# A change to a kernel

A Trainium2 kernel in raw Bass. Each change is traced through the code before it is run; then its result is given, and at the end why.

## The inputs

From the reference program:

~~~python
D_MODEL = 1024
BATCH = 1
SEQ = 512
DEPTH = 2
GRID_W = 64
CTX_LEN = 256
HEAD_DIM = 64
NA_HEADS = 4
NA_ROWS = 8
NA_COLS = 16
MLA_HEADS = 4
MLA_Q_LORA = 256
MLA_KV_LORA = 192
MLA_NOPE = 64
MLA_ROPE = 32
MLA_V = 64
SG_GROUPS = 4
SG_CHUNK = 128
SG_WIDTH = 256
GQA_HEADS = 4
GQA_KV_HEADS = 2
N_BRANCH = 4
BRANCH_WIDTH = 256
FFN_DIM = 2816
CONV_WIDTH = 3
Q_BLOCK = 128
ROPE_THETA = 10000.0
EPS = 1e-6
NEG_INF = -1e30
NA_IN = 3 * NA_HEADS * HEAD_DIM
MLA_IN = MLA_Q_LORA + MLA_KV_LORA + MLA_ROPE
SG_IN = 2 * SG_WIDTH
GQA_IN = (GQA_HEADS + 2 * GQA_KV_HEADS) * HEAD_DIM
IN_WIDTH = NA_IN + MLA_IN + SG_IN + GQA_IN
kernel_name = "hybrid_natten_mla_gmlp_gqa_diffusion_block"
~~~

The reference program's inputs, by name, type and shape:

~~~text
x: float32 [1, 512, 1024]
c: float32 [1, 1024]
ctx: float32 [1, 256, 1024]
c_ctx: float32 [1024]
w_ada: float32 [2, 1024, 6144]
b_ada: float32 [2, 6144]
w_in: float32 [2, 1024, 2272]
na_q_norm: float32 [2, 64]
na_k_norm: float32 [2, 64]
na_rpb: float32 [2, 4, 15, 31]
mla_cq_norm: float32 [2, 256]
mla_ckv_norm: float32 [2, 192]
mla_w_uq: float32 [2, 256, 384]
mla_w_ukv: float32 [2, 192, 512]
mla_q_norm: float32 [2, 96]
mla_k_norm: float32 [2, 96]
sg_v_norm: float32 [2, 256]
sg_w_s: float32 [2, 4, 128, 128]
sg_b_s: float32 [2, 4, 128]
gqa_q_norm: float32 [2, 64]
gqa_k_norm: float32 [2, 64]
w_branch: float32 [2, 4, 256, 1024]
w_gate: float32 [2, 4, 1024, 1024]
b_gate: float32 [2, 4, 1024]
w_out: float32 [2, 1024, 1024]
w_up: float32 [2, 1024, 5632]
conv_w: float32 [2, 3, 5632]
conv_b: float32 [2, 5632]
w_down: float32 [2, 2816, 1024]
~~~

## The kernel

This version passes the check below. Parts that the changes do not touch are left out, as marked.

~~~python
from contextlib import ExitStack
import concourse.bass as bass
from concourse import mybir
F32 = mybir.dt.float32
F32R = mybir.dt.float32r
ALU = mybir.AluOpType
ACT = mybir.ActivationFunctionType
AX = mybir.AxisListType
P = 128
D = 1024
KT = D // P
SEQ, CTX = 512, 256
T = SEQ + CTX
# ... lines 14 to 22 left out
EPS = 1e-6
# ... lines 24 to 30 left out
ADA_T = 6 * KT
ADA_1 = 2 * KT
ADA_SLOTS = 7
C_NAQ, C_NAK, C_GQ, C_GK, C_MQ, C_MK, C_CQ, C_CKV, C_BG = 0, 1, 2, 3, 4, 5, 6, 8, 10
C_W0, C_W1, C_W2, C_CB = (C_BG + NBR * KT + 2 * FFN_T * i for i in range(4))
N_PAR = C_CB + 2 * FFN_T
# ... lines 37 to 40 left out
ROT_MLA = [(i // 16) * 16 + (i + 8) % 16 for i in range(32)]
ROT_GQA = [(i + 16) % 32 for i in range(32)]
SIGNALS = """
w_hi w_lo block_done sub_gemm phase_pe phase_act phase_dve
# ... lines 45 to 51 stand in the diff
up_lin up_tap up_conv up_act up_mul up_hi up_lo down_add""".split()
class Base:
    def __init__(self):
        self.v = {}
    def __getitem__(self, name):
        return self.v.get(name, 0)
    def advance(self, **counts):
        for name, n in counts.items():
            self.v[name] = self.v.get(name, 0) + n
def width(l):
    return T if l < DEPTH - 1 else SEQ
def mod_tiles(l):
    return (ADA_T, 2) if l < DEPTH - 1 else (ADA_T - ADA_1, 1)
def segs(w):
    return [(0, SEQ), (SEQ, CTX)] if w == T else [(0, SEQ)]
def tasks(kind, l):
    out = []
    for h in range(NHEAD):
        for j in range(SEQ // P):
            if kind == "na":
                k0, n, tc = NA_WIN[j]
                out.append((h, j * P, [(k0, n), (SEQ, CTX)], tc))
            else:
                out.append((h, j * P, [(0, SEQ), (SEQ, CTX)], None))
        if width(l) == T:
            for j in range(CTX // P):
                out.append((h, SEQ + j * P, [(SEQ, CTX)], None))
    return out
class Item:
    def __init__(self, to, src, rows, w, gain, idx=0, rope=None, z=None):
        self.to, self.src, self.rows, self.w, self.gain, self.idx, self.rope = to, src, rows, w, gain, idx, rope
        self.z = len(src) if z is None else z
def items(kind, l):
    w = width(l)
    if kind == "mla":
        return ([Item("cq", [(0, 0, P, M_256), (1, 0, P, M_256)], (0, P), w, C_CQ),
                 Item("ckv", [(2, 0, P, M_192), (3, 0, HD, M_192)], (0, P), T, C_CKV),
                 Item("kr", [(3, 64, 96, M_MLA)], (64, 96), T, C_MK, rope=2)]
                + [Item("mq", [(4 + h, 0, P, M_MLA)], (0, P), w, C_MQ, h, rope=2) for h in range(NHEAD)]
                + [Item("mk", [(8 + h, 0, HD, M_64)], (0, HD), T, C_MK, h) for h in range(NHEAD)])
    if kind == "na":
        return ([Item("nq", [(t, 0, P, M_64)], (0, P), w, C_NAQ, t, z=len(segs(w))) for t in range(2)]
                + [Item("nk", [(2 + t, 0, P, M_64)], (0, P), T, C_NAK, t, z=2) for t in range(2)])
    return ([Item("gq", [(t, 0, P, M_64)], (0, P), w, C_GQ, t, rope=0) for t in range(2)]
            + [Item("gk", [(2, 0, P, M_64)], (0, P), T, C_GK, 0, rope=0)])
def tile_widths(kind, l):
    w = width(l)
    return {"mla": [w, w, T, T] + [w] * 4 + [T] * 4, "na": [w, w, T, T], "gs": [w, w, T]}[kind]
def events(kind):
    g, s = (lambda t: ("gemm", t)), (lambda i: ("stat", i))
    if kind == "mla":
# ... lines 103 to 106 left out
    return [g(0), g(1), s(0), g(2), s(1), s(2)]
def block_of(kind, t):
    if kind == "mla" and t >= 4:
        return (4, t == 7) if t < 8 else (5, False)
# ... lines 111 to 119 stand in the diff
    n = len(ts)
# ... lines 121 to 127 stand in the diff
    return dict(up_lin=2 * n, up_tap=(2 * len(segs(w)) - 1) * 2 * n, up_conv=2 * n, up_act=n, up_mul=n, up_hi=n,
                up_lo=n)
def hybrid_backbone_kernel(nc, x_in, cc_in, cb_in, w_ada, w_mod, w_all, par, sg_gain, sg_ws, sg_bs, bias_na, mask_na,
                           adab_in, mats_in, rope_in, out):
    x_spill = nc.dram_tensor("x_spill", (P, KT * T), F32, kind="Internal").ap()
    es = ExitStack()
    with es:
# ... lines 135 to 138 left out
        XY = sb("XY", [P, KT * T])
        H_hi, H_lo = sb("H_hi", [P, KT, T], F32R), sb("H_lo", [P, KT, T], F32R)
        F_hi, F_lo = sb("F_hi", [P, KT, T], F32R), sb("F_lo", [P, KT, T], F32R)
# ... lines 142 to 144 left out
        TM = sb("TM", [P, 5, T])
        PAR, MOD = sb("PAR", [P, N_PAR]), sb("MOD", [P, 2, ADA_T + ADA_1])
# ... lines 147 to 149 left out
        ROPE = sb("ROPE", [P, 4, SEQ])
        SM = sb("SM", [P, 64])
        PS = es.enter_context(nc.psum_tensor("PS", [P, 4096], F32))
        X3 = XY[:, :].rearrange("p (k t) -> p k t", k=KT)
        TAB = XY[:, 0:NHEAD * NAW].rearrange("p (h n) -> p h n", h=NHEAD)
        MASK = XY[:, NHEAD * NAW:(NHEAD + 1) * NAW]
# ... lines 156 to 162 stand in the diff
        NQ, NK, NV = ra(0, 2, T), ra(1536, 2, T), ra(3072, 6, 256)
        GQ, GK, GV = ra(0, 2, T), ra(1536, 1, T), ra(2304, 6, P)
        SV, SU = ra(3072, 6, 256), ra(4608, 2, T)
        BR, SIG = ra(0, NBR, T), ra(3072, 2, T)
        UA, UG = ra(0, 2, T), ra(1536, 2, T)
        ADA_W = [RA[:, BW * i:BW * (i + 1)] for i in range(ADA_SLOTS)]
        TMF = TM[:, :, :].rearrange("p a t -> p (a t)")
# ... lines 170 to 173 left out
        def pair(i, w=T):
            return PS[:, 1024 * i:1024 * i + w]
        def bank(i):
            return PS[:, 512 * i:512 * i + 512]
        def colmajor(ap):
            return ap.rearrange("p (c r) -> p r c", c=GRID_W)
        def rowmajor(ap):
            return ap.rearrange("p (r c) -> p r c", c=GRID_W)
        EPSB = SM[:, 63:64]
        def hcm(f, k):
            if k < 6:
                return f[:, 4:8, :].rearrange("p a t -> p (a t)")[:, SEQ * k:SEQ * (k + 1)]
            return f[:, 0:2, :].rearrange("p a t -> p (a t)")[:, SEQ * (k - 6):SEQ * (k - 5)]
        def f_store(f, ft, o0, q0, kind):
            if kind == "na" and q0 < SEQ:
                return f[o0:o0 + HD, ft, 0:SEQ].rearrange("p (r c) -> p c r", c=GRID_W)[:, q0 // 8:q0 // 8 + 16, :]
            return f[o0:o0 + HD, ft, q0:q0 + P]
        def ps_out(j, o0, q0, kind):
            o = bank(6 + j % 2)[o0:o0 + HD, 0:P]
            return o.rearrange("p (c r) -> p c r", r=8) if kind == "na" and q0 < SEQ else o
        def operands(kind, h):
            if kind == "mla":
                return MQ[0:MLA_K, h, :], MK[0:MLA_K, h, :], MV, HD * h, HD * (h % 2), 2 + h // 2
# ... lines 197 to 201 left out
        def dest(it):
            r0, r1 = it.rows
            if it.to in ("cq", "ckv"):
                return TT
# ... lines 206 to 211 stand in the diff
        mod_loaded = [sem("mod_loaded0"), sem("mod_loaded1")]
        cb_loaded = [sem("cb_loaded_latent"), sem("cb_loaded_context")]
        block = es.enter_context(nc.Block())
        def wait(eng, name, value):
            if not isinstance(value, int) or value > 0:
                eng.wait_ge(S[name], value)
        def begin(eng, n, *others):
            for o in others:
                wait(eng, "phase_" + o, n)
# ... lines 221 to 230 left out
        def _(sp):
# ... lines 232 to 238 left out
            for j in range(ADA_1):
# ... lines 240 to 242 left out
                if j == 3:
                    sp.dma_start(XY[:, :], x_in).then_inc(S["x_loaded"], 16)
# ... lines 245 to 248 left out
                    load(i * 2 + u, u)
            sp.wait_ge(S["phase_dve"], PHASES * DEPTH)
            sp.dma_start(out, X3[:, :, 0:SEQ]).then_inc(S["out_stored"], 16)
# ... lines 252 to 257 stand in the diff
            def modulation(l):
                n, streams = mod_tiles(l)
                for q in range(2):
# ... lines 261 to 266 left out
            pool.dma_start(PAR[:, :], par[0]).then_inc(S["par_loaded"], 16)
            pool.dma_start(MT[:, :, :], mats_in).then_inc(S["const_loaded"], 16)
            pool.dma_start(ROPE[:, :, :], rope_in).then_inc(S["const_loaded"], 16)
            for l in range(DEPTH):
                p0 = PHASES * l
                if l:
                    begin(pool, p0, "pe", "act", "dve")
                    pool.dma_start(PAR[:, :], par[l]).then_inc(S["par_loaded"], 16)
                    pool.dma_start(x_spill, XY[:, :]).then_inc(S["x_spilled"], 16)
                pool.dma_start(SGG[:, :], sg_gain[l]).then_inc(S["sg_loaded"], 16)
                pool.dma_start(SGW[:, :, :], sg_ws[l]).then_inc(S["sg_loaded"], 16)
                pool.dma_start(SGB[:, :, :], sg_bs[l]).then_inc(S["sg_loaded"], 16)
                if l:
                    pool.wait_ge(S["x_spilled"], 16)
# ... lines 281 to 288 stand in the diff
                modulation(l)
                begin(pool, p0 + PH_MERGE + 1, "act", "dve")
                pool.dma_start(XY[:, :], x_in if l == 0 else x_spill).then_inc(S["x_reloaded"], 16)
        @block.tensor
        def _(pe):
# ... lines 294 to 300 left out
            def gemm(pi, w, slot, terms):
                n = len(terms)
                for k, (c, r, m, hi, lo) in enumerate(terms):
                    for q, (x, y) in enumerate(((W_hi, hi), (W_hi, lo), (W_lo, hi))):
                        for s0, sn in segs(w):
                            ins = mm(pair(pi)[0:m, s0:s0 + sn], x[0:r, slot, c:c + m], y[0:r, s0:s0 + sn],
                                     k == 0 and q == 0, k == n - 1 and q == 2)
                return ins
            def f_terms(cols, first, rows=(P, P), m=P):
                return [(c, rows[k % 2], m, F_hi[:, first + k, :], F_lo[:, first + k, :]) for k, c in enumerate(cols)]
            H_TERMS = [(P * k, P, P, H_hi[:, k, :], H_lo[:, k, :]) for k in range(KT)]
# ... lines 312 to 320 left out
            def norm(ph, w):
                begin(pe, ph, "act", "dve")
                for k in range(KT):
                    pe.wait_ge(S["sq"], base["sq"] + k + 1)
                    for s0, sn in segs(w):
                        ins = mm(pair(3)[:, s0:s0 + sn], MT[:, M_ONE, :], SQ[k % 2][:, s0:s0 + sn],
                                 k == 0, k == KT - 1)
                    ins.then_inc(S["ss"], 1)
                base.advance(**norm_counts())
            def statistic(its, i):
# ... lines 331 to 337 stand in the diff
                        ins = mm(pair(3)[o0:o1, s0:s0 + sn], MT[r0:r1, mat, o0:o1],
                                 SQ[(c + q) % 2][r0:r1, s0:s0 + sn], q == 0, q == len(it.src) - 1)
                ins.then_inc(S["ss"], 1)
            def in_phase(kind, l, ph):
                begin(pe, ph, "act", "dve")
                its, b0 = items(kind, l), done[0]
                widths = tile_widths(kind, l)
                for what, t in events(kind):
                    if what == "stat":
                        statistic(its, t)
                        continue
                    if t >= 3:
                        i = max(n for n, x in enumerate(its) if any(s[0] == t - 3 for s in x.src))
                        pe.wait_ge(S["in_zn"], base["in_zn"] + sum(x.z for x in its[:i + 1]))
# ... lines 352 to 354 left out
                    if kind == "mla" and t >= 8:
                        pe.wait_ge(S["in_lo"], base["in_lo"] + 4)
                        terms = f_terms([HD * (t - 8), 256 + HD * (t - 8)], 6, (P, HD), HD)
                    elif kind == "mla" and t >= 4:
                        pe.wait_ge(S["in_lo"], base["in_lo"] + 2)
# ... lines 360 to 363 left out
                if kind == "na":
                    pe.wait_ge(S["h_perm"], base["h_perm"] + 2 * KT)
                pe.wait_ge(S["in_zn"], base["in_zn"] + sum(x.z for x in its))
# ... lines 367 to 370 left out
                else:
                    first, n_blocks, kg, nv, x_hi, x_lo = 3, 4, 2, 384, H_hi, H_lo
                for g in range(n_blocks):
                    b = b0 + first + g
                    have_block(b)
                    for tb in range(T // P):
                        for kk in range(kg):
                            k = g * kg + kk
                            r, c, kf = P, nv * kk, k
                            if kind == "mla":
                                r, c, kf = (P, HD)[k], 512 + 256 * k, 6 + k
                            if kind == "na" and tb < SEQ // P:
# ... lines 383 to 392 left out
                if kind == "gs":
                    pe.wait_ge(S["tok_copy"], base["tok_copy"] + 2)
                    for t in range(2):
                        b = done[0]
                        have_block(b)
                        gemm(t, width(l), b % 2, H_TERMS).then_inc(S["block_done"], 1)
                        done[0] += 1
# ... lines 400 to 405 stand in the diff
                    wait(pe, "s_exp", base["s_exp"] + j - 1 if j >= 2 else 0)
                    q, k, *_ = operands(kind, h)
                    c = 0
                    for k0, n in keys:
                        a = 0
                        while a < n:
                            m = min(n - a, 512 - (c + a) % 512)
                            ins = mm(pair(j % 2)[:, c + a:c + a + m], q[:, q0:q0 + P], k[:, k0 + a:k0 + a + m],
# ... lines 414 to 417 left out
                def transposes(j):
                    pe.wait_ge(S["s_norm"], base["s_norm"] + j + 1)
                    wait(pe, "s_pt", base["s_pt"] + j)
                    for t in range(sum(n for _, n in ts[j][2]) // P):
                        ins = nc.tensor.transpose(pair(2)[:, P * t:P * t + P], PB[j % 2][:, P * t:P * t + P],
                                                  MT[:, M_ID, :])
                    ins.then_inc(S["s_tr"], 1)
                def values(j):
                    h, q0, keys, _ = ts[j]
                    pe.wait_ge(S["s_pt"], base["s_pt"] + j + 1)
                    wait(pe, "s_lo", base["s_lo"] + j - 1 if j >= 2 else 0)
# ... lines 429 to 456 left out
            def merge(l, ph):
                begin(pe, ph, "act", "dve")
                w, b0 = width(l), done[0]
                def body(i, _):
                    for u in range(2):
                        b = b0 + (NBR + 1) * u
                        have_block(i * 10 + b)
                        for r in range(NBR):
                            wait(pe, "br_copy", i * 8 + (base["br_copy"] + NBR * u + r - 1))
                            gemm(2 + r % 2, w, b % 2, f_terms([256 * r, 256 * r + P], 2 * r)).then_inc(
                                S["sub_gemm" if r < NBR - 1 else "block_done"], 1)
                        for r in range(NBR):
                            b += 1
                            have_block(i * 10 + b)
                            wait(pe, "gate_sig", i * 8 + (base["gate_sig"] + NBR * u + r - 1))
# ... lines 472 to 475 left out
            def out_tiles(w, k_tiles, free):
                b0 = done[0]
                def body(i, _):
                    for u in range(2):
                        have_block(i * 2 + (b0 + u))
                        wait(pe, free, i * 2 + (base[free] + u - 1))
# ... lines 482 to 486 left out
            def ffn(l, ph):
                w = width(l)
                for g, n in enumerate(GROUPS):
                    begin(pe, ph + 2 * g, "act", "dve")
                    b0 = done[0]
                    def body(i, _):
                        for u in range(4):
                            have_block(i * 4 + (b0 + u))
                            wait(pe, "up_conv", i * 4 + (base["up_conv"] + u - 3))
# ... lines 496 to 503 left out
            pe.wait_ge(S["const_loaded"], 32)
# ... lines 505 to 528 left out
        def _(act):
            base = Base()
            done = [0]
            def op(o, i, func, **kw):
                return nc.scalar.activation(o, i, func, **kw)
# ... lines 534 to 540 left out
            def norm(ph, w, sc, sh):
                begin(act, ph, "pe", "dve")
                for k in range(KT):
                    if k >= 2:
# ... lines 545 to 554 stand in the diff
                    for c, (s0, sn) in enumerate(segs(w)):
                        ins = op(v[:, s0:s0 + sn], SQ[k % 2][:, s0:s0 + sn], ACT.Identity,
                                 scale=MOD[:, c, sc + k:sc + k + 1], bias=MOD[:, c, sh + k:sh + k + 1])
                    ins.then_inc(S["norm_v"], 1)
                    act.wait_ge(S["norm_v"], base["norm_v"] + k + 1)
                    op(H_hi[:, k, 0:w], v[:, 0:w], ACT.Copy).then_inc(S["norm_hi"], 1)
                base.advance(**norm_counts())
            def in_phase(kind, l, ph):
                begin(act, ph, "pe", "dve")
                its, b0 = items(kind, l), done[0]
                n_hi = 0
                for what, t in events(kind):
                    if what == "gemm":
                        bk, is_last = block_of(kind, t)
                        if is_last:
                            used(0, 0, b0 + bk)
                        else:
                            act.wait_ge(S["sub_gemm"], base["sub_gemm"] + (t - 4 if t < 8 else t - 5) + 1)
                        for i, it in enumerate(its):
                            if it.src[-1][0] != t:
                                continue
                            c = sum(len(x.src) for x in its[:i])
                            for q, (tile, r0, r1, _) in enumerate(it.src):
                                n, before = c + q - 2, 0
                                for m, x in enumerate(its):
                                    n -= len(x.src)
# ... lines 581 to 583 left out
                                if c + q >= 2:
                                    act.wait_ge(S["ss"], base["ss"] + before)
                                op(SQ[(c + q) % 2][r0:r1, 0:it.w], pair(tile % 3)[r0:r1, 0:it.w], ACT.Square
                                   ).then_inc(S["sq"], 1)
                        continue
# ... lines 589 to 604 stand in the diff
                for g in range(n_blocks):
                    used(0, 0, b0 + first + g)
                done[0] = b0 + first + n_blocks
                if kind == "gs":
                    op(GV[:, :, :], BANKS[:, :, 0:P], ACT.Copy).then_inc(S["tok_copy"], 1)
                    op(SV[:, :, :], BANKS[:, :, P:P + 256], ACT.Gelu_apprx_tanh).then_inc(S["tok_copy"], 1)
                    for t in range(2):
                        used(0, 0, done[0])
                        op(SU[:, t, 0:width(l)], pair(t, width(l)), ACT.Gelu_apprx_tanh).then_inc(S["sg_u"], 1)
                        done[0] += 1
                else:
                    op((MV if kind == "mla" else NV)[:, :, :], BANKS[:, :, 0:256], ACT.Copy).then_inc(S["tok_copy"], 1)
                base.advance(**in_counts(kind, l))
            def attention(kind, l, ph):
                begin(act, ph, "pe", "dve")
                ts = tasks(kind, l)
                scale = MLA_K ** -0.5 if kind == "mla" else HD ** -0.5
                def exp(j):
                    n = sum(x[1] for x in ts[j][2])
# ... lines 624 to 626 left out
                    op(PB[j % 2][:, 0:n], pair(j % 2, n), ACT.Exp, scale=scale, bias=SM[:, 36 + j % 4:37 + j % 4],
# ... lines 628 to 633 left out
                def copy_pt(j):
                    n = sum(x[1] for x in ts[j][2])
                    act.wait_ge(S["s_tr"], base["s_tr"] + j + 1)
                    wait(act, "s_pv", base["s_pv"] + j - 1 if j >= 2 else 0)
                    op(PT[j % 2][:, 0:n], pair(2, n), ACT.Copy).then_inc(S["s_pt"], 1)
# ... lines 639 to 648 left out
            def gating(l, ph):
                begin(act, ph, "pe", "dve")
                n_ch = width(l) // P
                for n in range(n_ch):
                    op(TM[:, n // 3, 256 * (n % 3):256 * (n % 3) + 256], SV[:, n, :], ACT.Square, accum_out=SM[:, n:n + 1]).then_inc(S["sg_sq"], 1)
# ... lines 654 to 657 left out
                for g in range(2):
                    act.wait_ge(S["sg_o"], base["sg_o"] + g + 1)
                    op(F_hi[:, 4 + g, 0:w], TM[:, 2 + g, 0:w], ACT.Copy).then_inc(S["sg_hi"], 1)
                base.advance(sg_sq=n_ch, sg_y0=1, sg_o=2, sg_hi=2)
            def merge(l, ph):
# ... lines 663 to 668 left out
                def body(i, _):
                    for u in range(2):
                        b = b0 + (NBR + 1) * u
                        for r in range(NBR):
# ... lines 673 to 676 left out
                            wait(act, "gate_mul", i * 8 + (base["gate_mul"] + NBR * (u - 1) + r + 1)
                                 if not isinstance(i, int) or u else 0)
                            op(BR[:, r, 0:w], pair(2 + r % 2, w), ACT.Copy).then_inc(S["br_copy"], 1)
                        if isinstance(i, int) and u == 0 and l < DEPTH - 1:
                            silu_c(1)
                        for r in range(NBR):
                            b += 1
                            used(i, 10, b)
                            wait(act, "gate_mul", i * 8 + (base["gate_mul"] + NBR * u + r - 1)
                                 if not isinstance(i, int) or u or r > 1 else 0)
                            op(SIG[:, r % 2, 0:w], pair(r % 2, w), ACT.Sigmoid,
                               bias=PAR[:, bass.ds(i * 2 + (u + C_BG + KT * r), 1)]).then_inc(S["gate_sig"], 1)
                repeat(act, KT // 2, body)
                done[0] += B_MERGE
                for k in range(KT):
                    act.wait_ge(S["gate_add"], base["gate_add"] + 3 * (k + 1))
                    op(F_hi[:, k, 0:w], X3[:, k, 0:w], ACT.Copy).then_inc(S["y_hi"], 1)
# ... lines 694 to 701 left out
            def ffn(l, ph):
                w = width(l)
                for g, n in enumerate(GROUPS):
                    begin(act, ph + 2 * g, "pe", "dve")
                    b0, t0 = done[0], sum(GROUPS[:g])
                    def body(i, _):
                        for u in range(4):
                            used(i, 4, b0 + u)
                            s, gate = u // 2, u % 2
                            wait(act, "up_lo", i * 2 + (base["up_lo"] + s - 1) if not isinstance(i, int) else 0)
                            col = u // 2 + t0 + FFN_T * gate
                            op((UA, UG)[gate][:, s, 0:w], pair(u, w), ACT.Identity,
                               scale=PAR[:, bass.ds(i * 2 + (C_W1 + col), 1)],
                               bias=PAR[:, bass.ds(i * 2 + (C_CB + col), 1)]).then_inc(S["up_lin"], 1)
# ... lines 716 to 732 left out
            act.wait_ge(S["const_loaded"], 32)
# ... lines 734 to 756 left out
        def _(dve):
            base = Base()
            done = [0]
            def tt(o, a, b, f):
                return nc.vector.tensor_tensor(o, a, b, f)
            def stt(o, a, s, b, f0, f1):
                return nc.vector.scalar_tensor_tensor(o, a, s, b, f0, f1)
            def sub(o, a, hi):
                return tt(o, a, hi.bitcast(F32), ALU.subtract)
            def split_lo(slot, n_hi):
                dve.wait_ge(S["w_hi"], n_hi)
                sub(W_lo[:, slot, :], W_st[:, slot, :], W_hi[:, slot, :]).then_inc(S["w_lo"], 1)
            def used(i, per, b, stop=False):
                dve.wait_ge(S["block_done"], i * per + (b + 1))
# ... lines 771 to 789 stand in the diff
                dve.wait_ge(S["adab_loaded"], 16)
                dve.wait_ge(S["ada_used"], ADA_1)
                v = PS[:, 0:2 * ADA_1].rearrange("p (j c) -> p c j", c=2)
                for c in range(2):
                    tt(MOD[:, c, 0:ADA_1], v[:, c, :], ADAB[:, 0:ADA_1], ALU.add).then_inc(S["mod_step"], 1)
                n_mod[0] += 2
                dve.wait_ge(S["mod_step"], n_mod[0])
            def norm(ph, w):
                begin(dve, ph, "pe", "act")
# ... lines 799 to 808 stand in the diff
                base.advance(**norm_counts())
            def in_phase(kind, l, ph):
                begin(dve, ph, "pe", "act")
                its, b0 = items(kind, l), done[0]
                z = n_lo = n_rope = 0
                for what, t in events(kind):
                    if what == "gemm":
# ... lines 816 to 820 left out
                        if kind == "na":
                            for k in (2 * t, 2 * t + 1):
                                for f, x in ((F_hi, H_hi), (F_lo, H_lo)):
                                    nc.vector.tensor_copy(colmajor(hcm(f, k)), rowmajor(x[:, k, 0:SEQ].bitcast(F32))
                                                          ).then_inc(S["h_perm"], 1)
# ... lines 826 to 839 stand in the diff
                            dve.wait_ge(S["in_hi"], base["in_hi"] + n_lo)
# ... lines 841 to 870 stand in the diff
                    dve.wait_ge(S["mask_loaded"], 16 * (l + 1))
                    for h in range(NHEAD):
                        tt(TAB[:, h, :], TAB[:, h, :], MASK, ALU.add).then_inc(S["mask_step"], 1)
                    dve.wait_ge(S["mask_step"], NHEAD * (l + 1))
                first, n_blocks = {"mla": (5, 1), "na": (4, 2), "gs": (3, 6)}[kind]
# ... lines 876 to 879 left out
            def attention(kind, l, ph):
                begin(dve, ph, "pe", "act")
                ts = tasks(kind, l)
                scale = MLA_K ** -0.5 if kind == "mla" else HD ** -0.5
                n_tab = [0]
                def maximum(j):
                    h, _, keys, tc = ts[j]
                    n = sum(x[1] for x in keys)
                    dve.wait_ge(S["scores"], base["scores"] + j + 1)
                    if tc is not None:
                        m, n_tab[0] = keys[0][1], n_tab[0] + 1
                        stt(pair(j % 2, m), TAB[:, h, tc:tc + m], 1.0 / scale, pair(j % 2, m), ALU.mult, ALU.add
                            ).then_inc(S["s_tab"], 1)
                        dve.wait_ge(S["s_tab"], base["s_tab"] + n_tab[0])
                    nc.vector.reduce_max(SM[:, 32 + j % 4:33 + j % 4], pair(j % 2, n), AX.X).then_inc(S["s_max"], 1)
# ... lines 895 to 922 left out
            def gating(l, ph):
# ... lines 924 to 940 left out
                for g in range(2):
# ... lines 942 to 945 left out
                    tt(o, o, SU[:, g, 0:w], ALU.mult).then_inc(S["sg_o"], 1)
                for g in range(2):
                    dve.wait_ge(S["sg_hi"], base["sg_hi"] + g + 1)
                    sub(F_lo[:, 4 + g, 0:w], TM[:, 2 + g, 0:w], F_hi[:, 4 + g, 0:w]).then_inc(S["sg_lo"], 1)
                base.advance(sg_step=c[0] - base["sg_step"], sg_y0=1, sg_vn=n_ch, sg_mix=2, sg_o=2, sg_hi=2, sg_lo=2)
            def merge(l, ph):
# ... lines 952 to 955 left out
                def mod_tile(i, s):
                    dve.wait_ge(mod_loaded[s % 2], i * (8 * per) + (8 * ADA_T * l + 16 * (s // 2 + 1)))
                    for c in range(streams):
                        if isinstance(i, int) and s == 0:
                            dve.wait_ge(S["cb_silu"], 2 * l + c + 1)
                        wait(dve, "mod_acc", i * (per * streams) + (2 * ADA_T * l + streams * s + c))
                        if s == 0:
                            wait(dve, "mod_fold", i * streams + KT * l)
# ... lines 964 to 966 left out
                def fold(i):
                    dve.wait_ge(S["mod_acc"], i * (per * streams) + (2 * ADA_T * l + streams * per))
                    for c in range(streams):
                        tt(MOD[:, c, bass.ds(i * per + ADA_1, per)], MOD_ACC[:, per * c:per * (c + 1)],
                           ADAB[:, bass.ds(i * per + (ADA_T * l + ADA_1), per)], ALU.add).then_inc(S["mod_fold"], 1)
                def body(i, _):
                    for u in range(2):
# ... lines 974 to 978 left out
                        for r in range(NBR):
# ... lines 980 to 984 left out
                            tt(t, SIG[:, r % 2, 0:w], BR[:, r, 0:w], ALU.mult).then_inc(S["gate_mul"], 1)
                            if r:
# ... lines 987 to 989 left out
                                tt(y, y, t, ALU.add).then_inc(S["gate_add"], 1)
# ... lines 991 to 996 left out
                for k in range(KT):
                    dve.wait_ge(S["y_hi"], base["y_hi"] + k + 1)
                    sub(F_lo[:, k, 0:w], X3[:, k, 0:w], F_hi[:, k, 0:w]).then_inc(S["y_lo"], 1)
# ... lines 1000 to 1013 left out
            def ffn(l, ph):
                w = width(l)
                taps = 2 * len(segs(w)) - 1
                for g, n in enumerate(GROUPS):
                    begin(dve, ph + 2 * g, "pe", "act")
                    b0, t0 = done[0], sum(GROUPS[:g])
                    def body(i, _):
                        for u in range(4):
# ... lines 1022 to 1027 left out
                            for s0, sn in segs(w):
                                e = s0 + sn
                                for cw, oo, ii in ((C_W0, (s0 + 1, e), (s0, e - 1)), (C_W2, (s0, e - 1), (s0 + 1, e))):
                                    ins = stt(o[:, oo[0]:oo[1]], ps[:, ii[0]:ii[1]],
                                              PAR[:, bass.ds(i * 2 + (cw + col), 1)], o[:, oo[0]:oo[1]],
                                              ALU.mult, ALU.add)
# ... lines 1034 to 1038 left out
                            if gate:
                                dve.wait_ge(S["up_conv"], i * 4 + (base["up_conv"] + u + 1))
                                dve.wait_ge(S["up_act"], i * 2 + (base["up_act"] + s + 1))
                                tt(UA[:, s, 0:w], UA[:, s, 0:w], UG[:, s, 0:w], ALU.mult).then_inc(S["up_mul"], 1)
# ... lines 1043 to 1046 left out
                                sub(fl, UA[:, s, 0:w], fh).then_inc(S["up_lo"], 1)
# ... lines 1048 to 1054 left out
            nc.vector.memset(EPSB, EPS)
            for b in range(2):
                dve.wait_ge(w_loaded[b], 16)
                split_lo(b, b + 1)
            for l in range(DEPTH):
                p0, w = PHASES * l, width(l)
# ... lines 1061 to 1067 stand in the diff
                for kind, ph in (("mla", PH_MLA), ("na", PH_NA), ("gs", PH_GS)):
                    in_phase(kind, l, p0 + ph)
                    end(dve, "dve")
                    attention(kind, l, p0 + ph + 1)
# ... lines 1072 to 1083 left out
def kernel(**inputs):
# ... lines 1085 to 1087 left out
    a = {k: np.asarray(v) for k, v in inputs.items()}
# ... lines 1089 to 1103 left out
    blocks, pars, sgg, sgw, sgb, bias = [], [], [], [], [], []
    o_mla, o_sg, o_gqa = 768, 768 + 480, 768 + 480 + 512
    qc, qr = np.arange(P) // 8, np.arange(P) % 8
    kc, kr = np.arange(384) // 8, np.arange(384) % 8
# ... lines 1108 to 1163 left out
    idx = np.arange(P)
# ... lines 1165 to 1170 left out
    rope = np.zeros((P, 4, SEQ), f)
    for e, (first, dim, rows) in enumerate(((0, HD, P), (64, 32, 96))):
# ... lines 1173 to 1192 left out
~~~

## The check

Each version is built for the chip and then run in the instruction-level simulator with its race detector on. The run must end, and the outputs must be finite and agree with the reference within bounds. A version can fail by a data race, a semaphore race, a deadlock, NaN or inf, wrong values, a read of memory that it has not written, or a refusal by the build. The simulator fills memory that was never written with NaN and refuses most reads of bytes that still belong to an earlier tile.

## Change 1, to the kernel above

~~~diff
--- before.py
+++ after.py
@@ -45,7 +45,7 @@
 ada_used mod_step silu_c cc_loaded par_loaded const_loaded sg_loaded bias_loaded mask_loaded mask_step
 adab_loaded cb_silu mod_acc mod_fold x_loaded x_reloaded x_spilled out_stored
 sq ss y0 newton norm_u norm_v norm_hi norm_lo
-in_zn in_hi in_lo h_perm rope_step kr_copy tok_done tok_copy
+y_sq in_zn in_hi in_lo h_perm rope_shuf rope_step kr_copy tok_done tok_copy
 scores s_tab s_max s_nm s_exp s_rinv s_norm s_tr s_pt s_pv s_hi s_lo
 sg_u sg_sq sg_y0 sg_step sg_vn sg_mix sg_add sg_o sg_hi sg_lo
 br_copy gate_sig gate_mul gate_add y_hi y_lo out_add
@@ -111,9 +111,10 @@
     return t, True
 def in_counts(kind, l):
     its = items(kind, l)
-    return dict(sq=sum(len(i.src) for i in its), ss=len(its), y0=len(its), newton=3 * len(its),
+    n_rope = sum(i.rope is not None for i in its)
+    return dict(sq=sum(len(i.src) for i in its), ss=len(its), y0=len(its), y_sq=len(its), newton=2 * len(its),
                 in_zn=sum(i.z for i in its), in_hi=4 * (kind == "mla"), in_lo=4 * (kind == "mla"),
-                rope_step=4 * sum(i.rope is not None for i in its), kr_copy=3 * (kind == "mla"),
+                rope_shuf=n_rope, rope_step=3 * n_rope, kr_copy=3 * (kind == "mla"),
                 sub_gemm=7 * (kind == "mla"), h_perm=2 * KT * (kind == "na"), tok_copy=2 if kind == "gs" else 1, sg_u=2 * (kind == "gs"))
 def att_counts(kind, l):
     ts = tasks(kind, l)
@@ -121,7 +122,7 @@
     return dict(scores=n, s_max=n, s_nm=n, s_exp=n, s_rinv=n, s_norm=n, s_tr=n, s_pt=n, s_pv=n, s_hi=n, s_lo=n,
                 s_tab=sum(t[3] is not None for t in ts))
 def norm_counts():
-    return dict(sq=KT, ss=KT, y0=1, newton=3, norm_u=KT, norm_v=KT, norm_hi=KT, norm_lo=KT)
+    return dict(sq=KT, ss=KT, y0=1, y_sq=1, newton=2, norm_u=KT, norm_v=KT, norm_hi=KT, norm_lo=KT)
 MERGE_COUNTS = dict(sub_gemm=3 * KT, br_copy=NBR * KT, gate_sig=NBR * KT, gate_mul=NBR * KT,
                     gate_add=(NBR - 1) * KT, y_hi=KT, y_lo=KT)
 def up_counts(w, n):
@@ -156,7 +157,9 @@
         PB = [XY[:, 3584 + T * i:3584 + T * (i + 1)] for i in range(2)]
         PT = [XY[:, 5120:5120 + T], TM[:, 0, :]]
         SQ = [TM[:, 0, :], TM[:, 1, :]]
-        Y0, RT, TT = TM[:, 2, :], TM[:, 3, :], TM[:, 4, :]
+        Y0 = [TM[:, 2, :], XY[:, 4480:4480 + T]]
+        RT = [TM[:, 3, :], XY[:, 4480 + T:4480 + 2 * T]]
+        TT = TM[:, 4, :]
         def ra(at, a, b):
             return RA[:, at:at + a * b].rearrange("p (a b) -> p a b", a=a)
         MQ, MK, MV = ra(0, 4, T), ra(3072, 4, T), ra(6144, 6, 256)
@@ -206,6 +209,10 @@
             if it.to == "kr":
                 return MK[r0:r1, 0, :]
             return {"mq": MQ, "mk": MK, "nq": NQ, "nk": NK, "gq": GQ, "gk": GK}[it.to][r0:r1, it.idx, :]
+        def rope_operands(it):
+            r0, r1 = (64, 96) if it.to in ("mq", "kr") else it.rows
+            d = MQ[r0:r1, it.idx, :] if it.to == "mq" else dest(it)
+            return d[:, 0:SEQ], TT[r0:r1, 0:SEQ]
         S = {n: sem(n) for n in SIGNALS}
         w_loaded = [sem("w_loaded0"), sem("w_loaded1")]
         ada_loaded = [sem(f"ada_loaded{i}") for i in range(ADA_SLOTS)]
@@ -252,6 +259,21 @@
             sp.wait_ge(S["out_stored"], 16)
         @block.gpsimd
         def _(pool):
+            done_rope = [0]
+            def rotate(kind, l):
+                tt = nc.gpsimd.tensor_tensor
+                for it in items(kind, l):
+                    if it.rope is None:
+                        continue
+                    n = 3 * done_rope[0]
+                    done_rope[0] += 1
+                    pool.wait_ge(S["rope_shuf"], done_rope[0])
+                    dl, s = rope_operands(it)
+                    r0, r1 = (64, 96) if it.rope else it.rows
+                    tt(s, s, ROPE[r0:r1, it.rope + 1, :], ALU.mult).then_inc(S["rope_step"], 1)
+                    tt(dl, dl, ROPE[r0:r1, it.rope, :], ALU.mult).then_inc(S["rope_step"], 1)
+                    pool.wait_ge(S["rope_step"], n + 2)
+                    tt(dl, dl, s, ALU.add).then_inc(S["rope_step"], 1)
             def load_mod(q, j):
                 pool.dma_start(MOD_W[q], w_mod[bass.ds(j, 1), :, :].rearrange("a p n -> (a p) n")
                                ).then_inc(mod_loaded[q], 16)
@@ -281,8 +303,11 @@
                 begin(pool, p0 + PH_NORM1 + 1, "act", "dve")
                 pool.dma_start(TAB, bias_na[l]).then_inc(S["bias_loaded"], 16)
                 pool.dma_start(MASK, mask_na).then_inc(S["mask_loaded"], 16)
+                pool.wait_ge(S["const_loaded"], 32)
+                rotate("mla", l)
                 begin(pool, p0 + PH_NA, "pe", "act", "dve")
                 pool.dma_start(CB[0], cb_in[0]).then_inc(cb_loaded[0], 16)
+                rotate("gs", l)
                 begin(pool, p0 + PH_MERGE, "pe", "act", "dve")
                 if l < DEPTH - 1:
                     pool.dma_start(CB[1], cb_in[1]).then_inc(cb_loaded[1], 16)
@@ -331,7 +356,7 @@
                 it = its[i]
                 c = sum(len(x.src) for x in its[:i])
                 pe.wait_ge(S["sq"], base["sq"] + c + len(it.src))
-                wait(pe, "newton", base["newton"] + 3 * i)
+                wait(pe, "newton", base["newton"] + 2 * i - 1 if i else 0)
                 o0, o1 = it.rows
                 for s0, sn in segs(it.w):
                     for q, (_, r0, r1, mat) in enumerate(it.src):
@@ -400,6 +425,7 @@
                 base.advance(**in_counts(kind, l))
             def attention(kind, l, ph):
                 begin(pe, ph, "act", "dve")
+                wait(pe, "rope_step", base["rope_step"])
                 ts = tasks(kind, l)
                 def scores(j):
                     h, q0, keys, _ = ts[j]
@@ -545,10 +571,12 @@
                         act.wait_ge(S["ss"], base["ss"] + k - 1)
                     op(SQ[k % 2][:, 0:w], X3[:, k, 0:w], ACT.Square).then_inc(S["sq"], 1)
                 act.wait_ge(S["ss"], base["ss"] + KT)
-                op(Y0[:, 0:w], pair(3, w), ACT.Abs_reciprocal_sqrt, bias=EPSB).then_inc(S["y0"], 1)
-                act.wait_ge(S["newton"], base["newton"] + 3)
+                op(Y0[0][:, 0:w], pair(3, w), ACT.Abs_reciprocal_sqrt, bias=EPSB).then_inc(S["y0"], 1)
+                act.wait_ge(S["y0"], base["y0"] + 1)
+                op(RT[0][:, 0:w], Y0[0][:, 0:w], ACT.Square).then_inc(S["y_sq"], 1)
+                act.wait_ge(S["newton"], base["newton"] + 2)
                 for k in range(KT):
-                    v = (Y0, TT)[k % 2]
+                    v = (Y0[0], TT)[k % 2]
                     act.wait_ge(S["norm_u"], base["norm_u"] + k + 1)
                     if k >= 2:
                         act.wait_ge(S["norm_lo"], base["norm_lo"] + k - 1)
@@ -589,16 +617,21 @@
                     it = its[t]
                     r0, r1 = it.rows
                     act.wait_ge(S["ss"], base["ss"] + t + 1)
-                    wait(act, "newton", base["newton"] + 3 * t)
-                    op(Y0[r0:r1, 0:it.w], pair(3)[r0:r1, 0:it.w], ACT.Abs_reciprocal_sqrt, bias=EPSB[r0:r1, :]
+                    y, r = Y0[t % 2][r0:r1, 0:it.w], RT[t % 2][r0:r1, 0:it.w]
+                    wait(act, "newton", base["newton"] + 2 * (t - 1) if t >= 2 else 0)
+                    op(y, pair(3)[r0:r1, 0:it.w], ACT.Abs_reciprocal_sqrt, bias=EPSB[r0:r1, :]
                        ).then_inc(S["y0"], 1)
+                    act.wait_ge(S["y0"], base["y0"] + t + 1)
+                    if t >= 2:
+                        act.wait_ge(S["in_zn"], base["in_zn"] + sum(x.z for x in its[:t - 1]))
+                    op(r, y, ACT.Square).then_inc(S["y_sq"], 1)
                     if it.to in ("cq", "ckv"):
                         for q, (_, s0, s1, _) in enumerate(it.src):
                             n_hi += 1
                             act.wait_ge(S["in_zn"], base["in_zn"] + n_hi)
                             op(F_hi[s0:s1, 3 + n_hi, 0:it.w], TT[s0:s1, 0:it.w], ACT.Copy).then_inc(S["in_hi"], 1)
                     if it.to == "kr":
-                        act.wait_ge(S["rope_step"], base["rope_step"] + 4)
+                        act.wait_ge(S["rope_step"], base["rope_step"] + 3)
                         for h in range(1, NHEAD):
                             op(MK[r0:r1, h, :], MK[r0:r1, 0, :], ACT.Copy).then_inc(S["kr_copy"], 1)
                 first, n_blocks = {"mla": (5, 1), "na": (4, 2), "gs": (3, 4)}[kind]
@@ -771,19 +804,24 @@
                 if not stop:
                     split_lo(b % 2, i * per + (b + 3))
             def newton(r0, r1, w, n, ss):
-                m, y, t = pair(3)[r0:r1, 0:w], Y0[r0:r1, 0:w], RT[r0:r1, 0:w]
-                b = base["newton"] + 3 * n
-                dve.wait_ge(S["y0"], base["y0"] + n + 1)
+                m, y, t = pair(3)[r0:r1, 0:w], Y0[n % 2][r0:r1, 0:w], RT[n % 2][r0:r1, 0:w]
+                b = base["newton"] + 2 * n
+                dve.wait_ge(S["y_sq"], base["y_sq"] + n + 1)
                 dve.wait_ge(S["ss"], ss)
-                stt(t, m, EPS, y, ALU.add, ALU.mult).then_inc(S["newton"], 1)
+                stt(t, m, EPS, t, ALU.add, ALU.mult).then_inc(S["newton"], 1)
                 dve.wait_ge(S["newton"], b + 1)
-                stt(t, t, -0.5, y, ALU.mult, ALU.mult).then_inc(S["newton"], 1)
+                stt(t, t, -3.0, y, ALU.add, ALU.mult).then_inc(S["newton"], 1)
                 dve.wait_ge(S["newton"], b + 2)
-                stt(t, t, 1.5, y, ALU.add, ALU.mult).then_inc(S["newton"], 1)
-                dve.wait_ge(S["newton"], b + 3)
             n_mod = [0]
             def one_plus_scale(c):
-                nc.vector.tensor_scalar_add(MOD[:, :, c:c + KT], MOD[:, :, c:c + KT], 1.0).then_inc(S["mod_step"], 1)
+                m = MOD[:, :, c:c + KT]
+                nc.vector.tensor_scalar(m, m, 1.0, -0.5, ALU.add, ALU.mult).then_inc(S["mod_step"], 1)
+                n_mod[0] += 1
+                dve.wait_ge(S["mod_step"], n_mod[0])
+            def halve_gains(l):
+                dve.wait_ge(S["par_loaded"], 16 * (l + 1))
+                g = PAR[:, 0:C_BG]
+                nc.vector.tensor_scalar_mul(g, g, -0.5).then_inc(S["mod_step"], 1)
                 n_mod[0] += 1
                 dve.wait_ge(S["mod_step"], n_mod[0])
             def ada():
@@ -799,10 +837,10 @@
                 newton(0, P, w, 0, base["ss"] + KT)
                 def lo(k):
                     dve.wait_ge(S["norm_hi"], base["norm_hi"] + k + 1)
-                    sub(H_lo[:, k, 0:w], (Y0, TT)[k % 2][:, 0:w], H_hi[:, k, 0:w]).then_inc(S["norm_lo"], 1)
+                    sub(H_lo[:, k, 0:w], (Y0[0], TT)[k % 2][:, 0:w], H_hi[:, k, 0:w]).then_inc(S["norm_lo"], 1)
                 for k in range(KT):
                     wait(dve, "norm_v", base["norm_v"] + k - 1 if k >= 2 else 0)
-                    tt(SQ[k % 2][:, 0:w], X3[:, k, 0:w], RT[:, 0:w], ALU.mult).then_inc(S["norm_u"], 1)
+                    tt(SQ[k % 2][:, 0:w], X3[:, k, 0:w], RT[0][:, 0:w], ALU.mult).then_inc(S["norm_u"], 1)
                     if k:
                         lo(k - 1)
                 lo(KT - 1)
@@ -826,14 +864,14 @@
                         continue
                     it = its[t]
                     r0, r1 = it.rows
-                    wait(dve, "in_zn", base["in_zn"] + z)
+                    rt = RT[t % 2]
                     newton(r0, r1, it.w, t, base["ss"] + t + 1)
                     for q, (tile, s0, s1, _) in enumerate(it.src):
                         src, d = pair(tile % 3), dest(it)
                         gain = PAR[s0:s1, it.gain + q:it.gain + q + 1]
                         if it.to in ("cq", "ckv"):
                             wait(dve, "in_lo", base["in_lo"] + n_lo)
-                            stt(TT[s0:s1, 0:it.w], src[s0:s1, 0:it.w], gain, RT[s0:s1, 0:it.w], ALU.mult, ALU.mult
+                            stt(TT[s0:s1, 0:it.w], src[s0:s1, 0:it.w], gain, rt[s0:s1, 0:it.w], ALU.mult, ALU.mult
                                 ).then_inc(S["in_zn"], 1)
                             z += 1
                             n_lo += 1
@@ -841,30 +879,22 @@
                             sub(F_lo[s0:s1, 3 + n_lo, 0:it.w], TT[s0:s1, 0:it.w], F_hi[s0:s1, 3 + n_lo, 0:it.w]
                                 ).then_inc(S["in_lo"], 1)
                         elif kind == "na":
-                            stt(colmajor(d[:, 0:SEQ]), rowmajor(src[r0:r1, 0:SEQ]), gain, rowmajor(RT[r0:r1, 0:SEQ]),
+                            stt(colmajor(d[:, 0:SEQ]), rowmajor(src[r0:r1, 0:SEQ]), gain, rowmajor(rt[r0:r1, 0:SEQ]),
                                 ALU.mult, ALU.mult).then_inc(S["in_zn"], 1)
                             if it.w == T:
-                                stt(d[:, SEQ:T], src[r0:r1, SEQ:T], gain, RT[r0:r1, SEQ:T], ALU.mult, ALU.mult
+                                stt(d[:, SEQ:T], src[r0:r1, SEQ:T], gain, rt[r0:r1, SEQ:T], ALU.mult, ALU.mult
                                     ).then_inc(S["in_zn"], 1)
                             z += it.z
                         else:
-                            stt(d[:, 0:it.w], src[r0:r1, 0:it.w], gain, RT[r0:r1, 0:it.w], ALU.mult, ALU.mult
+                            stt(d[:, 0:it.w], src[r0:r1, 0:it.w], gain, rt[r0:r1, 0:it.w], ALU.mult, ALU.mult
                                 ).then_inc(S["in_zn"], 1)
                             z += 1
                     if it.rope is not None:
                         dve.wait_ge(S["in_zn"], base["in_zn"] + z)
-                        if it.to == "mq":
-                            d, r0, r1 = MQ[64:96, it.idx, :], 64, 96
-                        dl, s = d[:, 0:SEQ], TT[r0:r1, 0:SEQ]
-                        n = base["rope_step"] + 4 * n_rope
+                        dl, s = rope_operands(it)
                         wait(dve, "in_lo", base["in_lo"] + n_lo)
-                        nc.vector.stream_shuffle(s, dl, ROT_MLA if it.rope else ROT_GQA).then_inc(S["rope_step"], 1)
-                        dve.wait_ge(S["rope_step"], n + 1)
-                        tt(s, s, ROPE[r0:r1, it.rope + 1, :], ALU.mult).then_inc(S["rope_step"], 1)
-                        tt(dl, dl, ROPE[r0:r1, it.rope, :], ALU.mult).then_inc(S["rope_step"], 1)
-                        dve.wait_ge(S["rope_step"], n + 3)
-                        tt(dl, dl, s, ALU.add).then_inc(S["rope_step"], 1)
-                        dve.wait_ge(S["rope_step"], n + 4)
+                        wait(dve, "rope_step", base["rope_step"] + 3 * n_rope)
+                        nc.vector.stream_shuffle(s, dl, ROT_MLA if it.rope else ROT_GQA).then_inc(S["rope_shuf"], 1)
                         n_rope += 1
                 if kind == "mla":
                     dve.wait_ge(S["bias_loaded"], 16 * (l + 1))
@@ -1061,7 +1091,7 @@
                 if l == 0:
                     ada()
                 one_plus_scale(SC1 + ADA_T * l)
-                dve.wait_ge(S["par_loaded"], 16 * (l + 1))
+                halve_gains(l)
                 end(dve, "dve")
                 norm(p0 + PH_NORM1, T)
                 end(dve, "dve")
~~~

### Trace

1. The diff, hunk by hunk.
- SIGNALS: adds `y_sq` and `rope_shuf`.
- Counts: `newton` drops to 2 per item, `y_sq` is 1, `rope_step` 3, `rope_shuf` 1. `norm_counts` likewise.
- Buffers: `Y0` and `RT` become pairs. Index 0 stays in TM. Index 1 is `XY[:, 4480:5248]` and `XY[:, 5248:6016]`.
- `rope_operands` is a helper.
- Pool: `rotate` does three `tensor_tensor` per rope item, called after the MASK load and after the `CB[0]` load.
- PE: statistic waits `2 * i - 1`; attention waits `rope_step`.
- ACT: squares Y0 into RT in norm and in_phase; `rope_step` + 3 before `kr_copy`.
- DVE: two-step newton, -0.5 folded into MOD and `PAR[:, 0:C_BG]`, a removed `in_zn` wait, and only the shuffle left of the rope.

2. Arithmetic. New: t = (m+eps)·y², then t = (t-3)·y. Old: y·(1.5-0.5(m+eps)y²). The new value is -2 times the old one. `halve_gains` multiplies columns 0..9, which cover C_NAQ to the second C_CKV column; `one_plus_scale` gives -0.5(1+s). The product returns the old value, and the MOD bias (shift) is not scaled. Values agree for norm1. The second `one_plus_scale` call is left out, but the function it would call is changed.

3. Does PAR scaling repeat? `par[l]` is loaded afresh for l=1 after `begin(pool, p0, ...)`, and `halve_gains` waits `16 * (l + 1)`. Once per layer, before `end(dve, "dve")`. It closes there.

4. Newton slots in in_phase. Item 0: ACT writes Y0[0], waits `y0`, squares into RT[0], increments `y_sq`; DVE waits `y_sq` base+1, steps to newton base+2. Item 1 uses index 1 with no reuse wait needed. Item 2 rewrites Y0[0] after newton base+2, which is item 0's second step, the last reader of Y0[0]. It rewrites RT[0] after `sum(x.z for x in its[:1])`, item 0's products. Item 3 waits newton base+4 and items 0..1. The reuse is covered, so the dropped DVE `in_zn` wait is replaced by this one through `y_sq`.

5. pair(3). PE statistic i=1 waits newton base+1: the first stt of item 0 has read m, and ACT's read finished before `y_sq`. For i=2 the value is base+3, again the first stt of item 1. Good.

6. Rope counters. mla has kr and four mq: 5 items, `rope_step` 15. gs has 3: 9, total 24 per layer; na adds 0. `n = 3 * done_rope[0]` runs 0, 3, ... 21, then 24 in layer 1, equal to `base + 3 * n_rope`. Pool waits `n + 2` before the add, so both multiplies are complete. The increments come from one engine, and DVE does not refill TT until the preceding item's three steps are done. No second producer can meet a wait.

7. Could rotate deadlock? ACT waits base+3 for kr. Pool reaches kr after `begin(pool, p0 + PH_NORM1 + 1, "act", "dve")`, whose phases end before mla starts, then `const_loaded`, then `rope_shuf`. DVE's kr shuffle needs `in_zn` and `in_lo` of earlier items. No cycle. rotate("gs") follows `begin(PH_NA)` and precedes PH_MERGE, so Pool arrives in time.

8. Rope legality. The Pool operands MQ, MK, GQ, GK, TT and ROPE are all SBUF, on the same partitions 64..95 or 0..127; no PSUM. The Trainium skill's GPSIMD page says Pool cannot touch PSUM and that each core serves its own 16 partitions; neither is violated. Scores read MQ only after PE's `wait(pe, "rope_step", base["rope_step"])`, 15 after mla. The in-phase mk writes are rows 0..63, apart from Pool's rows 64..95.

9. Norm uses index 0 alone. ACT writes `v = Y0[0]` after newton base+2, the last read of y. DVE reads RT[0], written by itself with a wait. X3 is live there, and index 1 is not touched.

10. Now the new home of index 1. Who else owns XY columns 4480..6015 during mla's in_phase? TAB and MASK sit below column 4480, where index 1 starts. PB[1] is 4352..5119 and PT[0] 5120..5887, both used in attention phases that `begin` separates. The DMA `x_in` of layer 0 has landed before norm reads X3. The reload waits for PH_MERGE + 1.

11. The remaining access is `pool.dma_start(x_spill, XY[:, :])` in layer 1. It reads all 6144 columns, 3 MiB, and its completion is `x_spilled` = 16. Which engine waits for it? In the printed lines only Pool: `pool.wait_ge(S["x_spilled"], 16)`. Formerly the first overwrite of XY was the Pool DMA into TAB, placed after that wait, and PB writes came after DVE's `bias_loaded` wait, hence also after the spill.

12. Does anything pass that knowledge to ACT before its first write of Y0[1]? Layer 1, mla, item 1 (ckv): ACT waits `ss` base+2, no newton wait since t < 2, then writes `XY[:, 4480:5248]`. Its chain: `begin(act, ph, "pe", "dve")`, `block_done`, `sq`, `ss`, item 0's `in_zn`. These come from PE, DVE and ACT. Of Pool's signals, DVE's layer 1 head waits only `par_loaded` 32, whose DMA is issued before the spill; the Trainium skill's DMA page says DMAs are not ordered by queue, and even that order would point to the earlier DMA. W blocks are loaded by sp. `bias_loaded` is waited after the events loop, and `rope_step` begins with item 2, kr. Both come after item 1. ACT's square into `XY[:, 5248:6016]` and DVE's newton there have the same gap.

13. Could time hide it? Norm1 and three GEMM tiles take longer than about 9 µs of transfer, so the values likely survive, but no edge orders the read of XY by the spill against ACT's write. Layer 0 has no spill. Some lines at the head of ACT's and PE's layer loops are left out; no printed line outside Pool waits on `x_spilled`, and the old code had no need of one.

14. Weighing. Newton slots, counters, signs and rope ordering all close. What remains is the layer 1 spill DMA reading XY columns 4480..6015 while ACT, then DVE, may write them for ckv. It is unordered on every schedule. The forecast is a data race report in layer 1's mla in_phase; a pass would require a wait in the unseen lines or a detector that looks only at actual overlap.

Verdict before the run: it fails with a data race (chance of passing: 22 in 100).

### Result

The version failed with a data race.

~~~text
RaceCondition: Single-core race (core 0)
WRITE(XY) without proper synchronization with prior op READ(XY) that updates x_spilled to 16, but this WRITE only waited on x_spilled >= 0. The prior op is SDMA packets on SWDGE queue 0 (qPoolDynamic) engines 0,1,2,3,4,5,6,7,8,9,10,11,12,13,14,15 (#61 on engine 0).
Prior Instruction I-211 :  PL DMACopy out=[dt.float32@x_spill_set:[[6144, 128], [1, 6144]]] in=[dt.float32@XY_set:[[6144, 128], [1, 6144]]] queue=qPoolDynamic mode=Copy oob_is_err=True cce_op=AluOpType.bypass single_packet=False ant_dge_precooked=False  update:S[x_spilled]+=16
Current Instruction I-11752 : ACT Activation wait:S[ss]>=44 out=[dt.float32@XY_set+4480:[[6144, 128], [1, 768]]] in=[dt.float32@PS_set+3072:[[4096, 128], [1, 768]], dt.float32@SM_set+63:[[64, 128], [1, 1]], 1, 0] func=ActivationFunctionType.Abs_reciprocal_sqrt  update:S[y0]++1
~~~

## Trying a fix

Steps 11 and 12 found it: ACT's I-11752 writes `Y0[1]` at XY+4480 after `ss` 44, unordered behind I-211's spill read. ACT must wait for `x_spilled` 16; its `y_sq` then orders DVE's `RT[1]` writes too, so one wait serves both halves.

~~~diff
--- before.py
+++ after.py
@@ -620,4 +620,6 @@
                     y, r = Y0[t % 2][r0:r1, 0:it.w], RT[t % 2][r0:r1, 0:it.w]
                     wait(act, "newton", base["newton"] + 2 * (t - 1) if t >= 2 else 0)
+                    if t == 1:
+                        wait(act, "x_spilled", 16 * l)
                     op(y, pair(3)[r0:r1, 0:it.w], ACT.Abs_reciprocal_sqrt, bias=EPSB[r0:r1, :]
                        ).then_inc(S["y0"], 1)
~~~

In layer 1 the wait asks for the spill's full count before ACT first touches columns 4480 to 6015; in layer 0 its value is 0 and none is emitted. The spill follows only earlier phases, so no cycle arises. DVE inherits the order through `y_sq`. The remaining risk is a second race on the Pool rotation or on left-out users of XY, which this first report hid; that seems the smaller likelihood. Chance of passing: 84 in 100.

The patched version passed the check.

The run confirms that one ACT wait before the first `Y0[1]` write cures the race, and DVE inherits the order through `y_sq`; the patched version was not run on a chip. The try's "before ACT first touches columns 4480 to 6015" holds for writes only: ACT's norm in layer 1 reads these columns as part of `X3` before the wait, which is safe beside a spill that also reads. In layer 1 ACT's item 1 can no longer overlap with the spill. The wait repeats in the na and gs phases, where it adds nothing. The head of ACT's `in_phase` would also serve, but earlier than needed.

## Why change 1 failed

The deciding rule is that a write over bytes that a DMA reads must be ordered after that read, and a wait for the DMA's full completion count gives this order. The Trainium skill's DMA page states what the full count shows for landed data; the message applies it to the source read. Within one ring a later packet's write also comes after an earlier packet's read, but no printed wait that reaches ACT's write rests on a later DMA of those rings. Before the change Y0 and RT were both in TM, and Pool's wait and then `bias_loaded` ordered the XY overwrites. The order is missing on a chip too; whether data would be damaged there is unclear (not run).

The trace in hindsight. The forecast was right. Steps 11 and 12 decided it, and 12 names the exact pair in the message. Step 4 is false in "Item 1 uses index 1 with no reuse wait needed": that slot lies in XY and needs the spill's wait. Step 13 counts three GEMM tiles before the write, but the sources of cq and ckv are tiles 0 to 3, which are four; it also gives no figure for the time of norm1 and the tiles, so its "values likely survive" is a guess. Step 10 places TAB and MASK below column 4480 without a printed NAW. Step 2 left the second `one_plus_scale` call unseen, and step 13 left the heads of the ACT and PE layer loops unseen. The message settles the latter doubt with `x_spilled >= 0`. The pass of the patched version supports the closed steps on signs, counters and rope order in the simulator.

To carry over. When scratch moves into a buffer that a DMA also reads, find each engine's first write there and check that it is ordered after the DMA's read, most simply by a wait for that DMA's full count, made by the engine itself or passed on to it. A wait on the issuing engine protects only what is ordered after that wait.
